# A change to a kernel

A Trainium2 kernel in raw Bass. Each change is traced through the code before it is run; then its result is given, and at the end why.

## The inputs

From the reference program:

~~~python
D_MODEL = 1024
BATCH = 1
SEQ = 256
DEPTH = 2
GRID_W = 64
CTX_LEN = 256
HEAD_DIM = 64
Q_BLOCK = 128
ROPE_THETA = 10000.0
NORM_EPS = 1e-6
GQA_HEADS = 8
GQA_KV_HEADS = 2
NA_HEADS = 4
NA_WIN_R = 8
NA_WIN_C = 16
RWKV_HEADS = 4
RWKV_N = 64
RWKV_W = RWKV_HEADS * RWKV_N
RWKV_DECAY_LORA = 32
RWKV_AAA_LORA = 32
RWKV_GATE_LORA = 64
RWKV_GN_EPS = 64e-5
MLA_HEADS = 4
MLA_Q_LORA = 384
MLA_KV_LORA = 256
MLA_NOPE = 64
MLA_ROPE = 32
MLA_V = 64
N_BRANCH = 4
GQA_W = GQA_HEADS * HEAD_DIM
NA_W = NA_HEADS * HEAD_DIM
MLA_W = MLA_HEADS * MLA_V
BRANCH_WIDTHS = (GQA_W, NA_W, RWKV_W, MLA_W)
MIX_W = GQA_W + NA_W + RWKV_W + MLA_W
IN_SPLITS = (GQA_W, GQA_KV_HEADS * HEAD_DIM, GQA_KV_HEADS * HEAD_DIM, NA_W, NA_W, NA_W,
             RWKV_W, RWKV_W, RWKV_W, MLA_Q_LORA, MLA_KV_LORA, MLA_ROPE, N_BRANCH * D_MODEL)
ALL_PARTS = (0, 1, 2, 3, 4, 5, 6, 7, 8, 9, 10, 11, 12)
KV_PARTS = (1, 2, 4, 5, 7, 8, 10, 11)
DENSE_FF = 2816
N_EXPERTS = 8
TOP_K = 2
EXPERT_FF = 1408
~~~

The reference program's inputs, by name, type and shape:

~~~text
x: float32 [1, 256, 1024]
c: float32 [1, 1024]
ctx: float32 [1, 256, 1024]
c_ctx: float32 [1024]
w_mod: float32 [2, 1024, 6144]
b_mod: float32 [2, 6144]
norm_mix_pre: float32 [2, 1024]
norm_mix_post: float32 [2, 1024]
norm_ffn_pre: float32 [2, 1024]
norm_ffn_post: float32 [2, 1024]
w_in: float32 [2, 1024, 7072]
gqa_q_norm: float32 [2, 64]
gqa_k_norm: float32 [2, 64]
na_rpb: float32 [2, 4, 15, 31]
rwkv_mu_x: float32 [2, 3, 1024]
rwkv_mu_p: float32 [2, 3, 256]
rwkv_w0: float32 [2, 2, 256]
rwkv_w1: float32 [2, 2, 1024, 32]
rwkv_w2: float32 [2, 2, 32, 256]
rwkv_a0: float32 [2, 2, 256]
rwkv_a1: float32 [2, 2, 1024, 32]
rwkv_a2: float32 [2, 2, 32, 256]
rwkv_g1: float32 [2, 2, 1024, 64]
rwkv_g2: float32 [2, 2, 64, 256]
rwkv_k_k: float32 [2, 256]
rwkv_k_a: float32 [2, 256]
rwkv_r_k: float32 [2, 4, 64]
rwkv_ln_w: float32 [2, 256]
rwkv_ln_b: float32 [2, 256]
mla_q_norm: float32 [2, 384]
mla_w_uq: float32 [2, 384, 384]
mla_kv_norm: float32 [2, 256]
mla_w_ukv: float32 [2, 256, 512]
w_branch: float32 [2, 1280, 1024]
w_out: float32 [2, 1024, 1024]
ffn_w_gate: float32 [1, 1024, 2816]
ffn_w_up: float32 [1, 1024, 2816]
ffn_w_down: float32 [1, 2816, 1024]
moe_w_router: float32 [1, 1024, 8]
moe_b_router: float32 [1, 8]
moe_w_gate: float32 [1, 8, 1024, 1408]
moe_w_up: float32 [1, 8, 1024, 1408]
moe_w_down: float32 [1, 8, 1408, 1024]
~~~

## The kernel

This version passes the check below. Parts that the changes do not touch are left out, as marked.

~~~python
import math
from contextlib import ExitStack
import numpy as np
import concourse.bass as bass
from concourse import mybir
F32 = mybir.dt.float32
F16 = mybir.dt.float16
ALU = mybir.AluOpType
ACT = mybir.ActivationFunctionType
AX = mybir.AxisListType
P = 128
D = 1024
SEQ = 256
CTX = 256
TOK = CTX + SEQ
DEPTH = 2
GRID_W = 64
GRID_H = SEQ // GRID_W
KD = D // P
TILES = TOK // P
HEAD = 64
NORM_EPS = 1e-6
GN_EPS = 64e-5
FF = 2816
FFC = FF // P
EXPERTS = 8
EFF = 1408
EFC = EFF // P
CHUNK = 64
LEVELS = 6
DECAY = math.exp(-0.5)
NA_ROWS = 2 * 8 - 1
NA_COLS = 2 * 16 - 1
NEG = -1e30
BRANCH_CHUNKS = (4, 2, 2, 2)
BRANCH_FIRST = (0, 4, 6, 8)
Z_Q, Z_K, Z_NQ, Z_NK, Z_R, Z_RK, Z_RV, Z_LMU, Z_CQ, Z_CKV, Z_KR = 0, 4, 5, 7, 9, 11, 13, 15, 17, 20, 22
Z_CHUNKS = 23
Z_STREAM = ([(Z_Q + i, True) for i in range(4)] + [(Z_K, False)]
# ... lines 40 to 42 left out
SLAB = 8
RING = 4
PARTS = 3
WSCALE = 64.0
UNSCALE = 1.0 / WSCALE
MOD_SLABS = 6 * KD
Z_SLABS = len(Z_STREAM)
Z_EVEN, Z_ODD = (Z_SLABS + 5) // 2, (Z_SLABS + 4) // 2
V_SLABS = 3
MLA_SLABS = 3
MERGE_SLABS = (4 * KD * KD + 10 * KD) // SLAB
OUT_SLABS = KD
FFN_SLABS = 2 * FFC + FFC * KD // SLAB
MOE_SLABS = EXPERTS * (2 * EFC + EFC * KD // SLAB)
LAYER_Z = []
SLABS = 0
for _l in range(DEPTH):
    LAYER_Z.append(SLABS + MOD_SLABS + Z_SLABS + V_SLABS + MLA_SLABS)
    SLABS = LAYER_Z[-1] + MERGE_SLABS + OUT_SLABS + (FFN_SLABS, MOE_SLABS)[_l]
V_BMOD, V_NMPRE, V_NMPOST, V_NFPRE, V_NFPOST = 0, 48, 56, 64, 72
V_MUP, V_QG, V_KG, V_MQ, V_MKV = 80, 86, 87, 88, 91
V_COLS = 93
B_W0, B_A0, B_KK, B_KA, B_RK, B_LNW, B_LNB = 0, 512, 1024, 1280, 1536, 1792, 2048
B_COLS = 2304
C_ID, C_ONES, C_BLK, C_ROT, C_ROTM, C_TRI, C_LEV, C_ROPE, C_EPS, C_LOW, C_FOLD = 0, 128, 256, 384, 512, 640, 1152, 1920, 2944, 2946, 3010
C_COLS = 3012
RW_ORDER = ((0, 1, 2, 3), (1, 0, 3, 2))
CHUNK_ORDER = ((0, 1), (1, 0))
class Steps:
    def __init__(self, eng, sem):
        self.eng, self.sem, self.n = eng, sem, 0
    def did(self, ins):
        ins.then_inc(self.sem, 1)
        self.n += 1
        return ins
    def settle(self):
        if self.n:
            self.eng.wait_ge(self.sem, self.n)
def build(nc, t):
    ctx = ExitStack()
    with ctx:
        def sb(name, cols, dt=F32):
            return ctx.enter_context(nc.sbuf_tensor(name, [P, cols], dt))
        sems = {}
        def S(name):
            if name not in sems:
                sems[name] = ctx.enter_context(nc.semaphore(name))
            return sems[name]
# ... lines 91 to 96 left out
        arena = sb("arena", Z_CHUNKS * TOK + KD * TOK + TILES * 640)[:, :]
        rkv = sb("rkv", TILES * 768)[:, :].rearrange("p (t c) -> p t c", t=TILES)
        kk = sb("kk", TILES * 256)[:, :].rearrange("p (t c) -> p t c", t=TILES)
        state = sb("state", 3 * 256)[:, :].rearrange("p (s j v) -> p s j v", s=3, j=4)
        lor = sb("lor", 2 * TOK)[:, :].rearrange("p (k t) -> p k t", k=2)
        yr = sb("yr", TILES * 256)[:, :].rearrange("p (t c) -> p t c", t=TILES)
        rows = sb("rows", B_COLS)[:, :]
        lora2 = sb("lora2", 512)[:, :]
# ... lines 105 to 115 left out
        bank = [ctx.enter_context(nc.psum_tensor(f"bank{i}", [P, 512], F32))[:, :] for i in range(8)]
        ident = cst[:, C_ID:C_ID + P]
        ones = cst[:, C_ONES:C_ONES + P]
        blk = cst[:, C_BLK:C_BLK + P]
        eps_col = cst[:, C_EPS:C_EPS + 1]
        gn_eps_col = cst[:, C_EPS + 1:C_EPS + 2]
        def tri(i):
            return cst[:, C_TRI + i * P:C_TRI + (i + 1) * P]
        def level(i):
            return cst[:, C_LEV + i * P:C_LEV + (i + 1) * P]
        def rope(i):
            return cst[:, C_ROPE + i * SEQ:C_ROPE + (i + 1) * SEQ]
        zT = arena[:, 0:Z_CHUNKS * TOK].rearrange("p (k t) -> p k t", k=Z_CHUNKS)
        MID = Z_CHUNKS * TOK
        mid = arena[:, MID:MID + KD * TOK].rearrange("p (k t) -> p k t", k=KD)
        VT = MID + KD * TOK
# ... lines 132 to 149 left out
        def cut(n):
            at[0] += n
            return arena[:, at[0] - n:at[0]]
        sw, aa, gg, kd, bb, eL, eN, eX, eA, Bd, Be = (cut(512).rearrange("p (d c) -> p d c", d=2) for _ in range(11))
        fmt_flat = cut(2048)
        fmt = fmt_flat.rearrange("p (q a t) -> p q a t", q=4, a=4)
        am = cut(4096).rearrange("p (u a t) -> p u a t", u=8, a=4)
        ct = cut(2048).rearrange("p (s u t) -> p s u t", s=2, u=8)
        Tm = cut(1024).rearrange("p (u t) -> p u t", u=8)
        TT = cut(1024).rearrange("p (u t) -> p u t", u=8)
        Xs = cut(1024).rearrange("p (u t) -> p u t", u=8)
        m1 = cut(512).rearrange("p (q t) -> p q t", q=4)
        gh = cut(1024).rearrange("p (c x q v) -> p c x q v", c=2, x=2, q=4)
        g0, h0 = gh[:, :, 0], gh[:, :, 1]
        ecol = small[:, 100:108]
        assert at[0] <= VT + TILES * 640
        rhs2, nwu = Xs, Tm
        oo = gg.rearrange("p d c -> p (d c)")
        bonus = rt_[:, 80:88]
        t1, t2 = eN, Bd
# ... lines 170 to 179 left out
        def qs(l):
            return slice(0, TOK) if l < DEPTH - 1 else slice(CTX, TOK)
        def segs(l):
            return [(slice(CTX, TOK), 0)] + ([(slice(0, CTX), 1)] if l < DEPTH - 1 else [])
        def qtiles(l):
            return range(TILES) if l < DEPTH - 1 else range(CTX // P, TILES)
        def units(l):
            return [(tt, h) for tt in qtiles(l) for h in range(16)]
        def unit_q(tt, h):
            c = slice(tt * P, (tt + 1) * P)
            if h < 8:
                return zT[64 * (h // 4):64 * (h // 4) + 64, Z_Q + h % 4, c]
            if h < 12:
                return zT[64 * (h % 2):64 * (h % 2) + 64, Z_NQ + (h - 8) // 2, c]
            return mid[:, h - 12, c]
        def unit_keys(tt):
            return CTX if tt < CTX // P else TOK
        def unit_k(tt, h):
            c = slice(0, unit_keys(tt))
            if h < 8:
                return zT[64 * (h // 4):64 * (h // 4) + 64, Z_K, c]
            if h < 12:
                return zT[64 * (h % 2):64 * (h % 2) + 64, Z_NK + (h - 8) // 2, c]
            return mid[:, 4 + h - 12, c]
        def unit_v(h, j):
            col = 64 * (h // 4) if h < 8 else 128 + 64 * (h - 8) if h < 12 else 384 + 64 * (h - 12)
            return vT[:, j, col:col + 64]
        def scores(u):
            return bank[(0, 1, 5)[u % 3]]
        def attended(u):
            return bank[(4, 7, 6)[u % 3]]
        def unit_scale(h):
            return HEAD ** -0.5 if h < 12 else 96 ** -0.5
        NORMS = [([Z_Q + i], blk, HEAD, [V_QG]) for i in range(4)] + [([Z_K], blk, HEAD, [V_KG]),
                 ([Z_CQ + i for i in range(3)], ones, 384, [V_MQ + i for i in range(3)]),
                 ([Z_CKV + i for i in range(2)], ones, 256, [V_MKV + i for i in range(2)])]
        def norm_cols(l, g):
            return qs(l) if g < 4 or g == 5 else slice(0, TOK)
        def rotations(l):
            gq = [(zT[:, Z_Q + i, CTX:TOK], 0) for i in range(4)] + [(zT[:, Z_K, CTX:TOK], 0)]
            return gq + [(zT[:, Z_KR, CTX:TOK], 1)] + [(mid[:, i, CTX:TOK], 1) for i in range(4)]
        T_LAT = CTX // P
        def out_rounds_before(l, j):
            return j if l == 0 else TILES + max(0, j - CTX // P)
        def has_out(l, j):
            return RW_ORDER[0][j] in qtiles(l)
        def unit_out(tt, h):
            chunk = h // 2 if h < 12 else 8 + (h - 12) // 2
            return slice(64 * (h % 2), 64 * (h % 2) + 64), chunk, slice(tt * P, (tt + 1) * P)
        def fresh_slab(seen, split, blocks):
            seen[0] += blocks
            first = split[0]
            split[0] = max(first, min((seen[0] - 1) // SLAB + PARTS, SLABS))
            return range(first, split[0])
        def post_out(l, which, m):
            w = qs(l).stop - qs(l).start
            if l % 2 and which:
                return bank[4 + m // 2][:, 256 * (m % 2):256 * (m % 2) + 256]
            return bank[4 + m % 4][:, 0:w]
        def post_bank_free(pe, l, which, m):
            if m >= 4:
                pe.wait_ge(S("po_sq"), KD * (2 * l + which) + m - 3)
# ... lines 242 to 254 left out
        def post_sum(pe, l, which):
            q, pc = qs(l), 2 * l + which
            for k in range(KD):
                pe.wait_ge(S("po_sq"), KD * pc + k + 1)
                ins = pe.matmul(bank[0][:, 0:q.stop - q.start], ones, sqy[:, k, q], start=k == 0, stop=k == KD - 1)
            ins.then_inc(S("po_ss"), 1)
# ... lines 261 to 275 left out
        RQ = 2 * 2
        ROUNDS = TILES
        LAYER_VEC_LOADS = 4
# ... lines 279 to 304 left out
        def _(pool):
# ... lines 306 to 309 left out
            pool.wait_ge(S("rel_ev"), 8)
            pool.dma_start(t["scratch"], relrow[0:56, :]).then_inc(S("rel_out"), 16)
            pool.wait_ge(S("rel_out"), 16)
            for l in range(DEPTH):
                if l:
                    pool.wait_ge(S(f"xb{l - 1}"), 1)
                pool.dma_start(mux, t["mux"][l]).then_inc(S("vec_in"), 16)
                pool.dma_start(rows, t["rows"][l:l + 1, :].broadcast_to([P, B_COLS])).then_inc(S("vec_in"), 16)
                pool.dma_start(lora2, t["lora2"][l]).then_inc(S("vec_in"), 16)
                pool.dma_start(lw, t["lw"][l]).then_inc(S("vec_in"), 16)
                for j in range(ROUNDS):
                    rr = l * ROUNDS + j
                    for lev in range(1, LEVELS):
                        for d in range(2):
                            n = (lev - 1) % 2
                            if lev == 1 and d == 0:
                                pool.wait_ge(S("am_done"), 8 * (rr + 1))
                            if lev > 2:
                                pool.wait_ge(S("x_mm"), 10 * rr + 2 * (lev - 3) + d + 1)
                            pool.tensor_tensor(ct[:, n, 4 * d:4 * d + 4, :], am[:, 4 * d:4 * d + 4, 0, :],
                                               level(lev).unsqueeze(1).broadcast_to([P, 4, P]), ALU.mult
                                               ).then_inc(S("ct_done"), 1)
                    pool.wait_ge(S("yt_mm"), 10 * (rr + 1))
                    for d in range(2):
                        pool.tensor_copy(rhs2[:, 4 * d:4 * d + 4, 0:64],
                                         eX[:, d, :].rearrange("p (h c) -> p h c", h=4)).then_inc(S("rhs_left"), 1)
        @block.scalar
        def _(act):
            A = Steps(act, S("act_steps"))
            def rsqrt(out, src, scale, eps, sem):
                A.did(act.activation(out, src, ACT.Ln, bias=eps, scale=scale))
                A.settle()
                act.activation(out, out, ACT.Exp, scale=-0.5).then_inc(sem, 1)
            def rates(rr):
                for n, x in enumerate((sw, aa)):
                    act.wait_ge(S("w_pre"), 2 * rr + n + 1)
                    act.activation(x, x, ACT.Sigmoid).then_inc(S("w_sig"), 1)
            def deviation(no):
                act.wait_ge(S("o_var"), no + 1)
                A.did(act.activation(rt[:, 16:24], rt[:, 16:24], ACT.Ln, scale=1.0 / HEAD, bias=gn_eps_col))
                A.settle()
                act.activation(rt[:, 16:24], rt[:, 16:24], ACT.Exp, scale=-0.5).then_inc(S("o_rs"), 1)
            seen, high = [0], [0]
            def highs(blocks):
                for c in fresh_slab(seen, high, blocks):
                    act.wait_ge(S(f"slab_in{c % RING}"), 16 * (c // RING + 1))
                    if c >= PARTS:
                        act.wait_ge(S("slab_used"), c - PARTS + 1)
                    act.activation(parts[:, c % PARTS, 0], ring[:, c % RING], ACT.Copy, scale=WSCALE).then_inc(S("split_hi"), 1)
# ... lines 359 to 367 left out
            for l in range(DEPTH):
# ... lines 369 to 442 left out
                U = units(l)
# ... lines 444 to 469 left out
                def outputs(j):
                    no = out_rounds_before(l, j)
                    act.wait_ge(S("o_mm"), no + 1)
                    if no:
                        act.wait_ge(S("yr"), no)
                    o4 = oo.rearrange("p (q x c) -> p q x c", q=4, x=2)
                    for x, b in enumerate((7, 3)):
                        act.activation(o4[:, :, x, :], bank[b][:, 0:256].rearrange("p (q c) -> p q c", q=4), ACT.Copy).then_inc(S("o_read"), 1)
                for j in range(ROUNDS):
                    rr = l * ROUNDS + j
                    if j == 0:
                        rates(rr)
                    act.wait_ge(S("cum"), rr + 1)
                    for dst, b, s in ((eX, 0, -DECAY), (eL, 5, -DECAY), (eN, 5, DECAY), (eA, 1, -DECAY)):
                        act.activation(dst, bank[b].rearrange("p (d c) -> p d c", d=2), ACT.Exp, scale=s
                                       ).then_inc(S("decays"), 1)
                    act.wait_ge(S("st"), 2 * rr + l + 1)
                    act.activation(ecol, bank[2][:, 0:8], ACT.Exp, scale=-DECAY).then_inc(S("decays"), 1)
                    if j and has_out(l, j - 1):
                        outputs(j - 1)
                    for i in range(0, RQ, 2):
                        act.wait_ge(S("fm_tr"), RQ * rr + i + 1)
                        act.activation(fmt[:, i], bank[i].rearrange("p (a t) -> p a t", a=4), ACT.Copy
                                       ).then_inc(S("fm_a"), 1)
                    for d in range(2):
                        act.wait_ge(S("t_tr"), 2 * rr + d + 1)
                        act.activation(Tm[:, 4 * d:4 * d + 4], bank[d].rearrange("p (u t) -> p u t", u=4), ACT.Copy
                                       ).then_inc(S("t_ev"), 1)
                    for lev in range(1, LEVELS):
                        for d in range(2):
                            act.wait_ge(S("x_mm"), 10 * rr + 2 * (lev - 1) + d + 1)
                            if lev > 1:
                                act.wait_ge(S("yt_mm"), 10 * rr + 2 * (lev - 2) + d + 1)
                            act.activation(Xs[:, 4 * d:4 * d + 4], bank[2 + d].rearrange("p (u t) -> p u t", u=4),
                                           ACT.Copy).then_inc(S("x_ev"), 1)
                        if lev == 3 and j and has_out(l, j - 1):
                            deviation(out_rounds_before(l, j - 1))
                    act.wait_ge(S("av_mm"), rr + 1)
                    act.activation(rhs2[:, :, 64:128], bank[0].rearrange("p (u c) -> p u c", u=8), ACT.Copy
                                   ).then_inc(S("av_ev"), 1)
                    for d in range(2):
                        act.wait_ge(S("wu_mm"), 2 * rr + d + 1)
                        act.activation(nwu[:, 4 * d:4 * d + 4], bank[2 + d].rearrange("p (u c) -> p u c", u=4),
                                       ACT.Copy, scale=-1.0).then_inc(S("nwu"), 1)
                    act.wait_ge(S("g0_mm"), rr + 1)
                    for c in range(2):
                        act.activation(gh[:, c], bank[(5, 1)[c]].rearrange("p (x q v) -> p x q v", x=2, q=4), ACT.Copy
                                       ).then_inc(S("g0_ev"), 1)
                    if j < ROUNDS - 1:
                        rates(rr + 1)
                outputs(ROUNDS - 1)
                deviation(out_rounds_before(l, ROUNDS - 1))
                for i, tt in enumerate(qtiles(l)):
# ... lines 523 to 526 left out
                for i in range(4 * KD):
# ... lines 528 to 530 left out
                    if i >= 2:
                        act.wait_ge(S("gated"), gi - 1)
                    act.activation(gate_sb[:, i % 2, 0:w], bank[i % 2][:, 0:w], ACT.Sigmoid, scale=UNSCALE).then_inc(S("gate"), 1)
                    highs(BRANCH_CHUNKS[i % 4])
                post_norm(act, highs, l, 0)
# ... lines 536 to 569 left out
        def _(pe):
            slabs = [0]
            def mm(out, lhsT, rhs, start=True, stop=True, skip=False):
                return pe.matmul(out, lhsT, rhs, start=start, stop=stop, skip_group_check=skip)
            def slab():
                n = slabs[0]
                slabs[0] += 1
                pe.wait_ge(S("split_lo"), n + 1)
                return parts[:, n % PARTS]
            def frees_last(ins):
                if slabs[0] > 1:
                    ins.then_inc(S("slab_used"), 1)
# ... lines 582 to 596 left out
            def by_token(out, x_of, w_of, n):
                for k in range(n):
                    mm(out, x_of(0, k), w_of(0, k), k == 0, False)
                    mm(out, x_of(1, k), w_of(0, k), False, False)
                    ins = mm(out, x_of(0, k), w_of(1, k), False, k == n - 1)
                return ins
# ... lines 603 to 608 left out
            for l in range(DEPTH):
# ... lines 610 to 690 left out
                ROT = 2
# ... lines 692 to 746 left out
                def rates(j):
                    for n in range(2):
                        for d in range(2):
                            r0 = 64 * n + 32 * d
                            tile = RW_ORDER[d][j]
                            ins = mm(bank[(0, 1, 2, 4)[2 * n + d]][:, 0:256], lor[r0:r0 + 32, 0, tile * P:(tile + 1) * P], lora2[r0:r0 + 32, 0:256])
                        ins.then_inc(S("w_mm"), 1)
                U8 = [(d, h, 4 * d + h, 2 * d + h // 2, slice(64 * (h % 2), 64 * (h % 2) + 64)) for d in range(2) for h in range(4)]
                def outputs(j):
                    for d, h, u, qq, hh in U8:
                        o = bank[(7, 3)[h % 2]][:, 64 * qq:64 * qq + 64]
                        mm(o, am[:, u, 3], rkv[:, RW_ORDER[d][j], 512 + 64 * h:576 + 64 * h], True, False, True)
                        mm(o, am[:, u, 1], nwu[:, u, 64:128], False, False, True)
                        for s in range(2):
                            c = CHUNK_ORDER[d][s]
                            cs = slice(64 * c, 64 * c + 64)
                            ins = mm(o[cs, :], m1[hh, qq, cs], state[hh, (2 * j + s) % 3, qq], False, s == 1, True)
                    ins.then_inc(S("o_mm"), 1)
                def gates(j):
                    for d in range(2):
                        tile = RW_ORDER[d][j]
                        ins = mm(bank[d][:, 0:256], lor[64 * d:64 * d + 64, 1, tile * P:(tile + 1) * P], lora2[64 * d:64 * d + 64, 256:512])
                    ins.then_inc(S("g_mm"), 1)
                for j in range(ROUNDS):
                    rr = l * ROUNDS + j
                    tau = [RW_ORDER[d][j] for d in range(2)]
                    out = RW_ORDER[0][j] in qtiles(l)
                    def v_of(d, h, rows_=slice(0, P)):
                        return rkv[rows_, tau[d], 512 + 64 * h:576 + 64 * h]
                    if j == 0:
                        rates(j)
                    pe.wait_ge(S("w_pre"), 2 * rr + 2)
                    pe.wait_ge(S("w_sig"), 2 * rr + 1)
                    for b, of in ((0, (0, 2)), (5, (1, 3)), (1, (2, 0))):
                        for d in range(2):
                            mm(bank[b][:, 256 * d:256 * d + 256], tri(of[d]), sw[:, d, :])
                    for qq in range(RQ):
                        ins = mm(bank[2][:, 2 * qq:2 * qq + 2], sw[:, qq // 2, P * (qq % 2):P * (qq % 2) + P],
                                 blk.rearrange("p (c x) -> p c x", c=2)[:, :, 0])
                    ins.then_inc(S("cum"), 1)
                    if j and has_out(l, j - 1):
                        pe.wait_ge(S("m1"), rr)
                        outputs(j - 1)
                    for d in range(2):
                        pe.wait_ge(S("prod"), 2 * rr + d + 1)
                        for hp in range(2):
                            if d and hp and out_rounds_before(l, j):
                                pe.wait_ge(S("o_read"), 2 * out_rounds_before(l, j))
                            for a, x in enumerate((eX, eL, Bd, eN)):
                                ins = pe.transpose(bank[2 * d + hp][:, a * P:(a + 1) * P], x[:, d, P * hp:P * hp + P], ident)
                            ins.then_inc(S("fm_tr"), 1)
                    for d, h, u, qq, hh in U8:
                        if h % 2 == 0:
                            pe.wait_ge(S(("fm_a", "fm_d")[qq % 2]), 2 * rr + qq // 2 + 1)
                        if u >= 4:
                            pe.wait_ge(S("am_done"), 8 * rr + u - 3)
                        elif u == 0:
                            pe.wait_ge(S("decays"), 5 * (rr + 1))
                        b = bank[4 + u % 4]
                        mm(b[:, 0:256], fmt[hh, qq, 2], fmt[hh, qq, 0:2])
                        mm(b[:, 256:512], fmt[hh, qq, 3], fmt[hh, qq, 0:2]).then_inc(S("a_mm"), 1)
                    for d in range(2):
                        pe.wait_ge(S("tt0"), 2 * rr + d + 1)
                        for h in range(4):
                            ins = pe.transpose(bank[d][:, h * P:(h + 1) * P], TT[:, 4 * d + h], ident)
                        ins.then_inc(S("t_tr"), 1)
                    for lev in range(1, LEVELS):
                        for d in range(2):
                            pe.wait_ge(S("ct_done"), 10 * rr + 2 * (lev - 1) + d + 1)
                            if lev == 1:
                                pe.wait_ge(S("t_ev"), 2 * rr + d + 1)
                            else:
                                pe.wait_ge(S("inv"), 10 * rr + 2 * (lev - 2) + d + 1)
                            for h in range(4):
                                ins = mm(bank[2 + d][:, h * P:(h + 1) * P], ct[:, (lev - 1) % 2, 4 * d + h], Tm[:, 4 * d + h])
                            ins.then_inc(S("x_mm"), 1)
                        for d in range(2):
                            pe.wait_ge(S("x_ev"), 10 * rr + 2 * (lev - 1) + d + 1)
                            for h in range(4):
                                u = 4 * d + h
                                if lev < LEVELS - 1:
                                    mm(bank[4 + d][:, h * P:(h + 1) * P], TT[:, u], Xs[:, u])
                                ins = mm(bank[6 + d][:, h * P:(h + 1) * P], Xs[:, u], TT[:, u])
                            ins.then_inc(S("yt_mm"), 1)
                        if lev == 2 and j and has_out(l, j - 1):
                            gates(j - 1)
                    if j and has_out(l, j - 1):
                        pe.wait_ge(S("g_read"), out_rounds_before(l, j - 1) + 1)
                    for d, h, u, qq, hh in U8:
                        ins = mm(bank[0][:, 64 * u:64 * u + 64], am[:, u, 2], v_of(d, h))
                    ins.then_inc(S("av_mm"), 1)
                    pe.wait_ge(S("inv"), 10 * (rr + 1))
                    pe.wait_ge(S("av_ev"), rr + 1)
                    pe.wait_ge(S("rhs_left"), 2 * (rr + 1))
                    for d, h, u, qq, hh in U8:
                        ins = mm(bank[2 + d][:, h * P:(h + 1) * P], TT[:, u], rhs2[:, u])
                        if h == 3:
                            ins.then_inc(S("wu_mm"), 1)
                    pe.wait_ge(S("nwu"), 2 * (rr + 1))
                    for d, h, u, qq, hh in U8:
                        ins = mm(bank[4][hh, qq * P:(qq + 1) * P], nwu[:, u, 0:64], am[:, u, 1])
                    ins.then_inc(S("m1_mm"), 1)
                    pe.wait_ge(S("prod_end"), rr + 1)
                    for d, h, u, qq, hh in U8:
                        for c in range(2):
                            cs, b = slice(64 * c, 64 * c + 64), bank[(5, 1)[c]]
                            mm(b[hh, 64 * qq:64 * qq + 64], nwu[cs, u, 0:64], Be[cs, d, 64 * h:64 * h + 64])
# ... lines 854 to 856 left out
                    ins.then_inc(S("g0_mm"), 1)
                    if j < ROUNDS - 1:
                        pe.wait_ge(S("m1"), rr + 1)
                        pe.wait_ge(S("g0_ev"), 2 * (rr + 1))
                        rates(j + 1)
                    pe.wait_ge(S("g0_ev"), 2 * (rr + 1))
                    for s in range(2):
                        pe.wait_ge(S("st"), 2 * rr + s + l + 1)
                        for d, h, u, qq, hh in U8:
                            ins = mm(bank[6][hh, 256 * s + 64 * qq:256 * s + 64 * qq + 64], g0[hh, CHUNK_ORDER[d][s], qq],
                                     state[hh, (2 * j + s) % 3, qq])
                        ins.then_inc(S("st_mm"), 1)
                outputs(ROUNDS - 1)
                gates(ROUNDS - 1)
                yb = TILES * l
                for i, tt in enumerate(qtiles(l)):
# ... lines 873 to 879 left out
                pe.wait_ge(S("yr_ev"), yb + len(qtiles(l)))
                pe.wait_ge(S("st"), (2 * ROUNDS) * (l + 1) + l + 1)
                for i in range(4 * KD):
                    m, br = divmod(i, 4)
# ... lines 884 to 944 left out
        def _(dve):
            V = Steps(dve, S("vec_steps"))
            vs = S("vec_steps")
            def bc(x, *shape):
                return x.broadcast_to(list(shape))
            seen, low = [0], [0]
            def lows(blocks):
                for c in fresh_slab(seen, low, blocks):
                    dve.wait_ge(S("split_hi"), c + 1)
                    dve.scalar_tensor_tensor(out=parts[:, c % PARTS, 1], in0=ring[:, c % RING], scalar=WSCALE, in1=parts[:, c % PARTS, 0],
                                             op0=ALU.mult, op1=ALU.subtract).then_inc(S("split_lo"), 1)
# ... lines 956 to 967 left out
            for l in range(DEPTH):
# ... lines 969 to 1142 left out
                def rates(j):
                    rr = l * ROUNDS + j
                    for n, (dst, row) in enumerate(((sw, B_W0), (aa, B_A0))):
                        dve.wait_ge(S("w_mm"), 2 * rr + n + 1)
                        for d in range(2):
                            ins = dve.tensor_tensor(dst[:, d], bank[(0, 1, 2, 4)[2 * n + d]][:, 0:256], rows[:, row + 256 * d:row + 256 * d + 256], ALU.add)
                        ins.then_inc(S("w_pre"), 1)
                    dve.wait_ge(S("w_sig"), 2 * rr + 2)
                    if rr:
                        dve.wait_ge(S("prod_end"), rr)
                    V.did(dve.scalar_tensor_tensor(out=kd, in0=aa, scalar=-1.0, in1=bc(rows[:, B_KA:B_KA + 256].unsqueeze(1), P, 2, 256),
                                                   op0=ALU.add, op1=ALU.mult))
                    for d in range(2):
                        V.did(dve.tensor_tensor(bb[:, d], kk[:, RW_ORDER[d][j]], aa[:, d], ALU.mult))
                    V.settle()
                    for d in range(2):
                        V.did(dve.scalar_tensor_tensor(out=kd[:, d], in0=kd[:, d], scalar=1.0, in1=rkv[:, RW_ORDER[d][j], 256:512],
                                                       op0=ALU.add, op1=ALU.mult))
                    V.settle()
                def bonus_of(j):
                    for d in range(2):
                        V.did(dve.tensor_tensor(t1[:, d], rkv[:, RW_ORDER[d][j], 0:256], kd[:, d], ALU.mult))
                    V.settle()
                    V.did(dve.tensor_tensor(t1, t1, bc(rows[:, B_RK:B_RK + 256].unsqueeze(1), P, 2, 256), ALU.mult))
                    V.settle()
                    V.did(dve.tensor_reduce(bonus, t13, AX.X, ALU.add))
                    V.settle()
                def readout(j, part):
                    no = out_rounds_before(l, j)
                    if part == 0:
                        dve.wait_ge(S("o_read"), 2 * (no + 1))
                        V.did(dve.tensor_reduce(rt[:, 24:32], o3, AX.X, ALU.add))
                        V.settle()
                        V.did(dve.scalar_tensor_tensor(out=o3, in0=bc(rt[:, 24:32].unsqueeze(2), P, 8, 64), scalar=-1.0 / HEAD, in1=o3,
                                                       op0=ALU.mult, op1=ALU.add))
                        V.settle()
                    elif part == 1:
                        V.did(dve.tensor_tensor(t13, o3, o3, ALU.mult))
                        V.settle()
                        dve.tensor_reduce(rt[:, 16:24], t13, AX.X, ALU.add).then_inc(S("o_var"), 1)
                    elif part == 2:
                        dve.wait_ge(S("o_rs"), no + 1)
                        V.did(dve.tensor_tensor(o3, o3, bc(rt[:, 16:24].unsqueeze(2), P, 8, 64), ALU.mult))
                        V.settle()
                        V.did(dve.tensor_tensor(o2, o2, bc(rows[:, B_LNW:B_LNW + 256].unsqueeze(1), P, 2, 256), ALU.mult))
                        for d in range(2):
                            V.did(dve.tensor_tensor(t2[:, d].rearrange("p (h c) -> p h c", h=4),
                                                    rkv[:, RW_ORDER[d][j], 512:768].rearrange("p (h c) -> p h c", h=4),
                                                    bc(bonus[:, 4 * d:4 * d + 4].unsqueeze(2), P, 4, 64), ALU.mult))
                        V.settle()
                    elif part == 3:
                        V.did(dve.tensor_tensor(o2, o2, bc(rows[:, B_LNB:B_LNB + 256].unsqueeze(1), P, 2, 256), ALU.add))
                        V.settle()
                        V.did(dve.tensor_tensor(o2, o2, t2, ALU.add))
                        V.settle()
                        dve.wait_ge(S("g_mm"), no + 1)
                        for d in range(2):
                            ins = dve.tensor_tensor(o2[:, d], o2[:, d], bank[d][:, 0:256], ALU.mult)
                        ins.then_inc(S("g_read"), 1)
                    else:
                        dve.wait_ge(S("g_read"), no + 1)
                        for d in range(2):
                            tile = RW_ORDER[d][j]
                            ins = dve.tensor_tensor(yr[:, tile], yr[:, tile], o2[:, d], ALU.add)
                        ins.then_inc(S("yr"), 1)
                        dve.wait_ge(S("yr"), no + 1)
                for j in range(ROUNDS):
                    rr = l * ROUNDS + j
                    tau = [RW_ORDER[d][j] for d in range(2)]
                    out = RW_ORDER[0][j] in qtiles(l)
                    if j == 0:
                        rates(j)
                    dve.wait_ge(S("decays"), 5 * (rr + 1))
                    for d in range(2):
                        dve.tensor_tensor(eX[:, d], eX[:, d], kk[:, tau[d]], ALU.mult)
                        dve.tensor_tensor(eL[:, d], eL[:, d], rkv[:, tau[d], 0:256], ALU.mult)
                        dve.tensor_tensor(Bd[:, d], bb[:, d], eN[:, d], ALU.mult)
                        dve.tensor_tensor(eN[:, d], eN[:, d], kd[:, d], ALU.mult).then_inc(S("prod"), 1)
                    dve.tensor_tensor(Be, bb, eA, ALU.mult)
                    dve.tensor_tensor(eA, eA, kd, ALU.mult).then_inc(S("prod_end"), 1)
                    for i in range(1, RQ, 2):
                        dve.wait_ge(S("fm_tr"), RQ * rr + i + 1)
                        dve.tensor_copy(fmt[:, i], bank[i].rearrange("p (a t) -> p a t", a=4)).then_inc(S("fm_d"), 1)
                    for u in range(8):
                        d = u // 4
# ... lines 1228 to 1231 left out
                        if u % 4 == 3:
# ... lines 1233 to 1236 left out
                            V.settle()
                            dve.tensor_tensor(TT[:, half], TT[:, half], bc(ident.unsqueeze(1), P, 4, P), ALU.add).then_inc(S("tt0"), 1)
                    dve.wait_ge(S("t_ev"), 2 * (rr + 1))
                    for lev in range(1, LEVELS):
                        for d in range(2):
                            half = slice(4 * d, 4 * d + 4)
                            dve.wait_ge(S("yt_mm"), 10 * rr + 2 * (lev - 1) + d + 1)
                            if lev > 1:
                                dve.wait_ge(S("inv"), 10 * rr + 2 * (lev - 2) + d + 1)
                            else:
                                dve.wait_ge(S("tt0"), 2 * rr + d + 1)
                            if lev < LEVELS - 1:
                                dve.tensor_tensor(Tm[:, half], Tm[:, half], bank[4 + d].rearrange("p (u t) -> p u t", u=4), ALU.subtract)
                            dve.tensor_tensor(TT[:, half], TT[:, half], bank[6 + d].rearrange("p (u t) -> p u t", u=4),
                                              ALU.subtract).then_inc(S("inv"), 1)
                        if j and has_out(l, j - 1):
                            readout(j - 1, lev - 1)
                    if out:
                        bonus_of(j)
                    dve.wait_ge(S("m1_mm"), rr + 1)
                    dve.tensor_tensor(m1, bank[4].rearrange("p (q t) -> p q t", q=4), fmt[:, :, 1, :], ALU.add).then_inc(S("m1"), 1)
                    if j < ROUNDS - 1:
                        rates(j + 1)
                    dve.wait_ge(S("g0_ev"), 2 * (rr + 1))
                    for s in range(2):
                        dve.wait_ge(S("st"), 2 * rr + s + l + 1)
# ... lines 1263 to 1397 left out
    for lev in range(LEVELS):
# ... lines 1399 to 1427 left out
def cut_blocks(w):
    r, c = w.shape
    return w.reshape(r // P, P, c // P, P).transpose(0, 2, 1, 3)
def by_output(w):
    b = cut_blocks(w)
    return b.transpose(1, 0, 2, 3).reshape(-1, P, P)
def columns(v):
    return np.ascontiguousarray(np.asarray(v).reshape(-1, P).T)
def padded(w, c):
    out = np.zeros((w.shape[0], c), w.dtype)
    out[:, :w.shape[1]] = w
    return out
def lay_out(i):
    i = {k: np.asarray(v) for k, v in i.items()}
    blocks, vecs, muxs, rows, lora2s, lws, rpbs = [], [], [], [], [], [], []
# ... lines 1443 to 1495 left out
    wr = np.concatenate([i["moe_w_router"][0].reshape(KD, P, EXPERTS).transpose(1, 0, 2).reshape(P, KD * EXPERTS),
                         np.tile(i["moe_b_router"][0][None, :], (P, 1))], 1)
    return {"w": slabs, "vec": np.concatenate(vecs, 1), "mux": np.stack(muxs), "rows": np.stack(rows), "lora2": np.stack(lora2s), "lw": np.stack(lws),
            "rpb": rpb, "sel": sel, "cst": cst, "x": fm, "c2": c2, "wr": wr}
def program(nc, arrays):
    t = {name: nc.dram_tensor(f"in_{name}", a.shape, mybir.dt.from_np(a.dtype), kind="ExternalInput").ap() for name, a in arrays.items()}
    t["scratch"] = nc.dram_tensor("rel_bias", [DEPTH * 4 * 7, GRID_W * GRID_W], F32, kind="Internal").ap()
    t["out"] = nc.dram_tensor("out_0", [P, KD, SEQ], F32, kind="ExternalOutput").ap()
    build(nc, t)
def kernel(**inputs):
    import concourse.bacc as bacc
    from concourse.bass_utils import run_bass_kernel_spmd as run
    nc = bacc.Bacc("TRN2", target_bir_lowering=False, num_devices=1)
    arrays = {name: np.ascontiguousarray(a) for name, a in lay_out(inputs).items()}
    program(nc, arrays)
    r = run(nc, [{f"in_{name}": a for name, a in arrays.items()}], core_ids=[0])
    got = r.results[0]["out_0"]
    return np.ascontiguousarray(got.transpose(2, 1, 0).reshape(1, SEQ, D))
~~~

## The check

Each version is built for the chip and then run in the instruction-level simulator with its race detector on. The run must end, and the outputs must be finite and agree with the reference within bounds. A version can fail by a data race, a semaphore race, a deadlock, NaN or inf, wrong values, a read of memory that it has not written, or a refusal by the build. The simulator fills memory that was never written with NaN and refuses most reads of bytes that still belong to an earlier tile.

## Change 1, to the kernel above

~~~diff
--- before.py
+++ after.py
@@ -163,7 +163,8 @@
         g0, h0 = gh[:, :, 0], gh[:, :, 1]
         ecol = small[:, 100:108]
         assert at[0] <= VT + TILES * 640
-        rhs2, nwu = Xs, Tm
+        rhs2, nwu = ct[:, 1], Tm
+        RATE_BANKS = (1, 5, 0, 7)
         oo = gg.rearrange("p d c -> p (d c)")
         bonus = rt_[:, 80:88]
         t1, t2 = eN, Bd
@@ -322,14 +323,14 @@
                     for lev in range(1, LEVELS):
                         for d in range(2):
                             n = (lev - 1) % 2
-                            if lev == 1 and d == 0:
-                                pool.wait_ge(S("am_done"), 8 * (rr + 1))
+                            if lev == 1:
+                                pool.wait_ge(S("am_done"), 8 * rr + 4 * (d + 1))
                             if lev > 2:
                                 pool.wait_ge(S("x_mm"), 10 * rr + 2 * (lev - 3) + d + 1)
                             pool.tensor_tensor(ct[:, n, 4 * d:4 * d + 4, :], am[:, 4 * d:4 * d + 4, 0, :],
                                                level(lev).unsqueeze(1).broadcast_to([P, 4, P]), ALU.mult
                                                ).then_inc(S("ct_done"), 1)
-                    pool.wait_ge(S("yt_mm"), 10 * (rr + 1))
+                    pool.wait_ge(S("x_mm"), 10 * rr + 8)
                     for d in range(2):
                         pool.tensor_copy(rhs2[:, 4 * d:4 * d + 4, 0:64],
                                          eX[:, d, :].rearrange("p (h c) -> p h c", h=4)).then_inc(S("rhs_left"), 1)
@@ -479,12 +480,13 @@
                     rr = l * ROUNDS + j
                     if j == 0:
                         rates(rr)
-                    act.wait_ge(S("cum"), rr + 1)
-                    for dst, b, s in ((eX, 0, -DECAY), (eL, 5, -DECAY), (eN, 5, DECAY), (eA, 1, -DECAY)):
+                    act.wait_ge(S("cum"), 2 * rr + 1)
+                    for dst, b, s in ((eX, 0, -DECAY), (eL, 2, -DECAY), (eN, 2, DECAY), (eA, 4, -DECAY)):
                         act.activation(dst, bank[b].rearrange("p (d c) -> p d c", d=2), ACT.Exp, scale=s
                                        ).then_inc(S("decays"), 1)
                     act.wait_ge(S("st"), 2 * rr + l + 1)
-                    act.activation(ecol, bank[2][:, 0:8], ACT.Exp, scale=-DECAY).then_inc(S("decays"), 1)
+                    act.wait_ge(S("cum"), 2 * rr + 2)
+                    act.activation(ecol, bank[1][:, 0:8], ACT.Exp, scale=-DECAY).then_inc(S("decays"), 1)
                     if j and has_out(l, j - 1):
                         outputs(j - 1)
                     for i in range(0, RQ, 2):
@@ -511,12 +513,12 @@
                         act.wait_ge(S("wu_mm"), 2 * rr + d + 1)
                         act.activation(nwu[:, 4 * d:4 * d + 4], bank[2 + d].rearrange("p (u c) -> p u c", u=4),
                                        ACT.Copy, scale=-1.0).then_inc(S("nwu"), 1)
+                    if j < ROUNDS - 1:
+                        rates(rr + 1)
                     act.wait_ge(S("g0_mm"), rr + 1)
                     for c in range(2):
                         act.activation(gh[:, c], bank[(5, 1)[c]].rearrange("p (x q v) -> p x q v", x=2, q=4), ACT.Copy
                                        ).then_inc(S("g0_ev"), 1)
-                    if j < ROUNDS - 1:
-                        rates(rr + 1)
                 outputs(ROUNDS - 1)
                 deviation(out_rounds_before(l, ROUNDS - 1))
                 for i, tt in enumerate(qtiles(l)):
@@ -749,9 +751,23 @@
                         for d in range(2):
                             r0 = 64 * n + 32 * d
                             tile = RW_ORDER[d][j]
-                            ins = mm(bank[(0, 1, 2, 4)[2 * n + d]][:, 0:256], lor[r0:r0 + 32, 0, tile * P:(tile + 1) * P], lora2[r0:r0 + 32, 0:256])
+                            ins = mm(bank[RATE_BANKS[2 * n + d]][:, 0:256], lor[r0:r0 + 32, 0, tile * P:(tile + 1) * P], lora2[r0:r0 + 32, 0:256])
                         ins.then_inc(S("w_mm"), 1)
                 U8 = [(d, h, 4 * d + h, 2 * d + h // 2, slice(64 * (h % 2), 64 * (h % 2) + 64)) for d in range(2) for h in range(4)]
+                def sums(j):
+                    rr = l * ROUNDS + j
+                    pe.wait_ge(S("w_pre"), 2 * rr + 2)
+                    pe.wait_ge(S("w_sig"), 2 * rr + 1)
+                    for b, of in ((0, (0, 2)), (2, (1, 3)), (4, (2, 0))):
+                        for d in range(2):
+                            ins = mm(bank[b][:, 256 * d:256 * d + 256], tri(of[d]), sw[:, d, :])
+                    ins.then_inc(S("cum"), 1)
+                    if j:
+                        pe.wait_ge(S("g0_ev"), 2 * rr)
+                    for qq in range(RQ):
+                        ins = mm(bank[1][:, 2 * qq:2 * qq + 2], sw[:, qq // 2, P * (qq % 2):P * (qq % 2) + P],
+                                 blk.rearrange("p (c x) -> p c x", c=2)[:, :, 0])
+                    ins.then_inc(S("cum"), 1)
                 def outputs(j):
                     for d, h, u, qq, hh in U8:
                         o = bank[(7, 3)[h % 2]][:, 64 * qq:64 * qq + 64]
@@ -775,15 +791,7 @@
                         return rkv[rows_, tau[d], 512 + 64 * h:576 + 64 * h]
                     if j == 0:
                         rates(j)
-                    pe.wait_ge(S("w_pre"), 2 * rr + 2)
-                    pe.wait_ge(S("w_sig"), 2 * rr + 1)
-                    for b, of in ((0, (0, 2)), (5, (1, 3)), (1, (2, 0))):
-                        for d in range(2):
-                            mm(bank[b][:, 256 * d:256 * d + 256], tri(of[d]), sw[:, d, :])
-                    for qq in range(RQ):
-                        ins = mm(bank[2][:, 2 * qq:2 * qq + 2], sw[:, qq // 2, P * (qq % 2):P * (qq % 2) + P],
-                                 blk.rearrange("p (c x) -> p c x", c=2)[:, :, 0])
-                    ins.then_inc(S("cum"), 1)
+                        sums(j)
                     if j and has_out(l, j - 1):
                         pe.wait_ge(S("m1"), rr)
                         outputs(j - 1)
@@ -805,13 +813,13 @@
                         b = bank[4 + u % 4]
                         mm(b[:, 0:256], fmt[hh, qq, 2], fmt[hh, qq, 0:2])
                         mm(b[:, 256:512], fmt[hh, qq, 3], fmt[hh, qq, 0:2]).then_inc(S("a_mm"), 1)
-                    for d in range(2):
-                        pe.wait_ge(S("tt0"), 2 * rr + d + 1)
-                        for h in range(4):
-                            ins = pe.transpose(bank[d][:, h * P:(h + 1) * P], TT[:, 4 * d + h], ident)
-                        ins.then_inc(S("t_tr"), 1)
                     for lev in range(1, LEVELS):
                         for d in range(2):
+                            if lev == 1:
+                                pe.wait_ge(S("tt0"), 2 * rr + d + 1)
+                                for h in range(4):
+                                    ins = pe.transpose(bank[d][:, h * P:(h + 1) * P], TT[:, 4 * d + h], ident)
+                                ins.then_inc(S("t_tr"), 1)
                             pe.wait_ge(S("ct_done"), 10 * rr + 2 * (lev - 1) + d + 1)
                             if lev == 1:
                                 pe.wait_ge(S("t_ev"), 2 * rr + d + 1)
@@ -820,6 +828,12 @@
                             for h in range(4):
                                 ins = mm(bank[2 + d][:, h * P:(h + 1) * P], ct[:, (lev - 1) % 2, 4 * d + h], Tm[:, 4 * d + h])
                             ins.then_inc(S("x_mm"), 1)
+                        if lev == LEVELS - 1:
+                            if j and has_out(l, j - 1):
+                                pe.wait_ge(S("g_read"), out_rounds_before(l, j - 1) + 1)
+                            for d, h, u, qq, hh in U8:
+                                ins = mm(bank[0][:, 64 * u:64 * u + 64], am[:, u, 2], v_of(d, h))
+                            ins.then_inc(S("av_mm"), 1)
                         for d in range(2):
                             pe.wait_ge(S("x_ev"), 10 * rr + 2 * (lev - 1) + d + 1)
                             for h in range(4):
@@ -830,11 +844,6 @@
                             ins.then_inc(S("yt_mm"), 1)
                         if lev == 2 and j and has_out(l, j - 1):
                             gates(j - 1)
-                    if j and has_out(l, j - 1):
-                        pe.wait_ge(S("g_read"), out_rounds_before(l, j - 1) + 1)
-                    for d, h, u, qq, hh in U8:
-                        ins = mm(bank[0][:, 64 * u:64 * u + 64], am[:, u, 2], v_of(d, h))
-                    ins.then_inc(S("av_mm"), 1)
                     pe.wait_ge(S("inv"), 10 * (rr + 1))
                     pe.wait_ge(S("av_ev"), rr + 1)
                     pe.wait_ge(S("rhs_left"), 2 * (rr + 1))
@@ -842,11 +851,16 @@
                         ins = mm(bank[2 + d][:, h * P:(h + 1) * P], TT[:, u], rhs2[:, u])
                         if h == 3:
                             ins.then_inc(S("wu_mm"), 1)
-                    pe.wait_ge(S("nwu"), 2 * (rr + 1))
+                    if j < ROUNDS - 1:
+                        rates(j + 1)
                     for d, h, u, qq, hh in U8:
+                        if h == 0:
+                            pe.wait_ge(S("nwu"), 2 * rr + d + 1)
                         ins = mm(bank[4][hh, qq * P:(qq + 1) * P], nwu[:, u, 0:64], am[:, u, 1])
                     ins.then_inc(S("m1_mm"), 1)
                     pe.wait_ge(S("prod_end"), rr + 1)
+                    if j < ROUNDS - 1:
+                        pe.wait_ge(S("w_pre"), 2 * rr + 3)
                     for d, h, u, qq, hh in U8:
                         for c in range(2):
                             cs, b = slice(64 * c, 64 * c + 64), bank[(5, 1)[c]]
@@ -857,8 +871,7 @@
                     ins.then_inc(S("g0_mm"), 1)
                     if j < ROUNDS - 1:
                         pe.wait_ge(S("m1"), rr + 1)
-                        pe.wait_ge(S("g0_ev"), 2 * (rr + 1))
-                        rates(j + 1)
+                        sums(j + 1)
                     pe.wait_ge(S("g0_ev"), 2 * (rr + 1))
                     for s in range(2):
                         pe.wait_ge(S("st"), 2 * rr + s + l + 1)
@@ -866,6 +879,7 @@
                             ins = mm(bank[6][hh, 256 * s + 64 * qq:256 * s + 64 * qq + 64], g0[hh, CHUNK_ORDER[d][s], qq],
                                      state[hh, (2 * j + s) % 3, qq])
                         ins.then_inc(S("st_mm"), 1)
+                pe.wait_ge(S("m1"), ROUNDS * (l + 1))
                 outputs(ROUNDS - 1)
                 gates(ROUNDS - 1)
                 yb = TILES * l
@@ -1145,8 +1159,10 @@
                     for n, (dst, row) in enumerate(((sw, B_W0), (aa, B_A0))):
                         dve.wait_ge(S("w_mm"), 2 * rr + n + 1)
                         for d in range(2):
-                            ins = dve.tensor_tensor(dst[:, d], bank[(0, 1, 2, 4)[2 * n + d]][:, 0:256], rows[:, row + 256 * d:row + 256 * d + 256], ALU.add)
+                            ins = dve.tensor_tensor(dst[:, d], bank[RATE_BANKS[2 * n + d]][:, 0:256], rows[:, row + 256 * d:row + 256 * d + 256], ALU.add)
                         ins.then_inc(S("w_pre"), 1)
+                def keys(j):
+                    rr = l * ROUNDS + j
                     dve.wait_ge(S("w_sig"), 2 * rr + 2)
                     if rr:
                         dve.wait_ge(S("prod_end"), rr)
@@ -1161,11 +1177,11 @@
                     V.settle()
                 def bonus_of(j):
                     for d in range(2):
-                        V.did(dve.tensor_tensor(t1[:, d], rkv[:, RW_ORDER[d][j], 0:256], kd[:, d], ALU.mult))
-                    V.settle()
-                    V.did(dve.tensor_tensor(t1, t1, bc(rows[:, B_RK:B_RK + 256].unsqueeze(1), P, 2, 256), ALU.mult))
-                    V.settle()
-                    V.did(dve.tensor_reduce(bonus, t13, AX.X, ALU.add))
+                        V.did(dve.tensor_tensor(t2[:, d], rkv[:, RW_ORDER[d][j], 0:256], kd[:, d], ALU.mult))
+                    V.settle()
+                    V.did(dve.tensor_tensor(t2, t2, bc(rows[:, B_RK:B_RK + 256].unsqueeze(1), P, 2, 256), ALU.mult))
+                    V.settle()
+                    V.did(dve.tensor_reduce(bonus, t2.rearrange("p d (h c) -> p (d h) c", h=4), AX.X, ALU.add))
                     V.settle()
                 def readout(j, part):
                     no = out_rounds_before(l, j)
@@ -1212,6 +1228,7 @@
                     out = RW_ORDER[0][j] in qtiles(l)
                     if j == 0:
                         rates(j)
+                        keys(j)
                     dve.wait_ge(S("decays"), 5 * (rr + 1))
                     for d in range(2):
                         dve.tensor_tensor(eX[:, d], eX[:, d], kk[:, tau[d]], ALU.mult)
@@ -1249,14 +1266,18 @@
                                 dve.tensor_tensor(Tm[:, half], Tm[:, half], bank[4 + d].rearrange("p (u t) -> p u t", u=4), ALU.subtract)
                             dve.tensor_tensor(TT[:, half], TT[:, half], bank[6 + d].rearrange("p (u t) -> p u t", u=4),
                                               ALU.subtract).then_inc(S("inv"), 1)
-                        if j and has_out(l, j - 1):
+                        if j and has_out(l, j - 1) and lev < LEVELS - 1:
                             readout(j - 1, lev - 1)
+                    if j < ROUNDS - 1:
+                        rates(j + 1)
+                    dve.wait_ge(S("m1_mm"), rr + 1)
+                    dve.tensor_tensor(m1, bank[4].rearrange("p (q t) -> p q t", q=4), fmt[:, :, 1, :], ALU.add).then_inc(S("m1"), 1)
+                    if j and has_out(l, j - 1):
+                        readout(j - 1, LEVELS - 2)
                     if out:
                         bonus_of(j)
-                    dve.wait_ge(S("m1_mm"), rr + 1)
-                    dve.tensor_tensor(m1, bank[4].rearrange("p (q t) -> p q t", q=4), fmt[:, :, 1, :], ALU.add).then_inc(S("m1"), 1)
                     if j < ROUNDS - 1:
-                        rates(j + 1)
+                        keys(j + 1)
                     dve.wait_ge(S("g0_ev"), 2 * (rr + 1))
                     for s in range(2):
                         dve.wait_ge(S("st"), 2 * rr + s + l + 1)
~~~

### Trace

1. Hunks in order.
 - Names: `rhs2` moves from `Xs` to `ct[:, 1]`, and `RATE_BANKS = (1, 5, 0, 7)` is new.
 - Pool: level 1 waits `am_done` per half. The left-half copy waits `x_mm` 10rr+8 instead of `yt_mm` 10(rr+1).
 - Act: `cum` counts two per round. Decays read banks 0, 2, 2, 4 and `ecol` reads bank 1. `rates(rr + 1)` moves before the `g0_mm` wait.
 - PE: `rates` uses banks 1, 5, 0, 7. `sums` is new and runs at j=0 or at the end of the previous round. TT transposes interleave with the level-1 products, and `av` moves inside level 5. `rates(j+1)` follows `wu`. `nwu` waits go per half, and `w_pre` 2rr+3 guards g0. The `g0_ev` wait before `rates` is gone. An `m1` wait precedes the last `outputs`.
 - DVE: `rates` is split into `rates` and `keys`. `bonus_of` uses `t2`. Readout part 4 moves after `m1`, followed by bonus, then keys.

2. `rhs2 = ct[:, 1]`: `ct` is [P, 2, 8, 128], so the view is [P, 8, 128], the same shape as `Xs`. Slot n=(lev-1)%2 is 1 for levels 2 and 4. Does the pool overwrite it while level 4 reads? At rr=0 the pool waits x_mm>=8, which is both halves of level 4. At rr=3 it waits 38. Level 5 reads slot 0. Matmuls complete in program order, so the slot is free.

3. Act's right half, columns 64:128, waits `av_mm`, which PE issues after level 5's x products. The pool's level-4 write to slot 1 was waited by PE through `ct_done`, so that write is ordered too. The two copies use disjoint columns. The next pool write to slot 1 is level 2 of rr+1, behind `am_done` 8(rr+1)+8. Those need `a_mm` of rr+1, issued after `wu` of rr. Both the WAR and the WAW close.

4. Pool level 1, d=0: `am_done` 8rr+4 covers u=0..3, and `am[:, 0:4, 0, :]` is what it reads. PE's own wait `8 * rr + u - 3` confirms one increment per u. The lines that build `am` are left out. For d=1 the wait is 8rr+8. Slot 0's last readers were level 5 of the previous round, before its `wu`.

5. The pool reads `eX` until `rhs_left`. Act rewrites `eX` at `cum` 2(rr+1)+1. PE waited `rhs_left` 2(rr+1) before `wu`, ahead of that sum. Ordered.

6. Transposes at level 1: bank 0, `t_tr` 2rr+1, `t_ev` 2rr+1, x product in bank 2; then bank 1 and bank 3. Could act block the second half? Act does both `t_ev` before any `x_ev`. PE needs no `x_ev` until both x products are issued. `tt0` d=1 needs only DVE, whose u=7 needs `a_mm` already issued. No cycle. Banks 0 to 3 were read through `fm_a`/`fm_d`, waited in the `a_mm` loop up to 2rr+2.

7. `av` in level 5 writes bank 0. With an output round before, `g_read` no+1 is waited; DVE gives it in part 3 after level 4, which needs `g_mm` (PE level 2) and `o_rs` (act level 3). Neither depends on level 5. Without one (j=0, or layer 1 with j up to 2), the last reader of bank 0 is `t_ev`, already waited. Level 5 writes only banks 6 and 7 beside it.

8. PE `rates(j+1)` after `wu`:
 - Bank 1: gates read by DVE, `g_read` waited, or `t_ev`.
 - Bank 5: level-4 `Tm` subtract, before `inv` 10(rr+1), waited.
 - Bank 0: `av_ev` rr+1, waited.
 - Bank 7: level-5 read, also `inv`.
 Act meanwhile reads banks 2 and 3. No shared bank.

9. `m1_mm` in bank 4: the last reader is the level-4 subtract, covered. The `nwu` waits are 2rr+1 at u=0 and 2rr+2 at u=4, matching halves. g0 writes banks 5 and 1 while DVE may still be reading rates. `w_pre` 2rr+3 is exactly n=0 of rr+1, the reads of banks 1 and 5. n=1 reads banks 0 and 7, which g0 leaves alone. In the last round no rates exist and the wait is skipped.

10. `sums(j+1)`, written with rr'=rr+1:
 - Bank 0: `w_pre` 2rr'+2 covers it.
 - Bank 2: act's `nwu` was waited.
 - Bank 4: `m1` rr+1 was waited.
 - Bank 1: `g0_ev` 2rr' is waited just before.
 - `sw`: `w_sig` 2rr'+1 covers it.
 At j=0 of either layer, banks 0 and 1 follow `w_pre`. Act waits 2rr+1 for banks 0, 2, 4 and 2rr+2 for bank 1. Totals are 1 and 2 at rr=0, 15 and 16 at rr=7.

11. Could act, DVE and PE wait in a ring at the round's end? Act: `nwu`, sigmoid of rr+1, g0 copy. DVE: `inv`, rates, m1, part 4, bonus, keys, state. PE: `wu`, rates, m1, g0, sums, state product. The sigmoid needs `w_pre`, which needs `w_mm`, issued before PE waits for `nwu`. `m1` needs `m1_mm`, which needs `nwu`, before act's sigmoid. Keys needs `w_sig` 2rr+4, available before `g0_mm` is wanted. The second sums group needs `g0_ev`, behind nothing later in PE. No ring.

12. Act now writes `eX`, `eL`, `eN`, `eA` of rr+1 while DVE may still be in part 4, bonus or keys. Does any touch them? Part 4 uses `o2` and `yr`. Bonus now uses `t2`=`Bd`, `kd`, `rkv`. Keys use `aa`, `kd`, `bb`, `kk`. The last `t13` use is part 1 at level 2, long before `w_pre`. `eA`'s g0 reads (lines partly left out) precede `sums` on PE. Had bonus stayed in `eN` this would race; the renaming closes it.

13. `Bd`: part 2 writes it and part 3 reads it at level 4; part 4 precedes bonus, and PE's transposes are done. `bonus` of j-1 is read in part 2 before bonus_of(j) writes it. `kd` is read by bonus before keys rewrites it, with a settle between. `sw` and `aa` are rewritten after `w_mm` of rr+1, behind every sums(j) product; `aa` was consumed by the settled keys(j).

14. Readout parts: levels 1 to 4 give parts 0 to 3, and `LEVELS - 2` = 4 is the else branch. At layer 0, act's `outputs(j-1)` in round j, from j=2 on, waits `yr` for j-2, raised in round j-1. After the loop at layer 0, act waits `yr` 3, raised in round 3. Nothing is skipped.

15. `outputs(j)` after `sums(j+1)`: bank 7 held rates, `w_pre` 2rr'+2 was waited; bank 3 held `wu`, `nwu` waited. Transposes into banks 0 to 2 wait `prod`, hence all 5 decays including `ecol` in bank 1; bank 3 waits `o_read`. The last `outputs` waits `m1` 4 or 8. Final gates: banks 0 and 1 free by `av_ev` and `g0_ev`.

16. First `rates(0)` of a layer newly writes banks 5 and 7, where attention's `scores` and `attended` also live. The old version wrote banks 0, 1, 2 and 4, also attention banks. PE's waits there are left out, so bank 7 stays unconfirmed. It is the one place the printed lines do not close.

17. Weighing: no fault was found in the printed lines. The riskiest new access is g0 into banks 5 and 1 behind early rates, closed by `pe.wait_ge(S("w_pre"), 2 * rr + 3)`. The next is early decays over `eN`, closed by moving bonus to `t2`. The forecast is a pass, with a residual risk of a bank 7 race at layer entry.

Verdict before the run: it passes the check (chance of passing: 84 in 100).

### Result

The version passed the check.

## Why change 1 passed

A near version failed with a data race:

~~~text
RaceCondition: Single-core race (core 0)
WRITE(arena) without proper synchronization with prior op READ(arena) which is DVE instruction #622, but this WRITE is only synchronized with DVE instructions through #618.
Prior Instruction I-25040 : DVE TensorReduce wait:S[vec_steps]>=228 out=[dt.float32@small_set+92:[[108, 128], [1, 8]]] in=[dt.float32@arena_set+3072:[[18432, 128], [64, 8], [1, 64]]] op=AluOpType.add axis=AxisListType.X  update:S[vec_steps]++1
Current Instruction I-2462 : ACT Activation out=[dt.float32@arena_set+3072:[[18432, 128], [1, 512]]] in=[dt.float32@bank2_set:[[512, 128], [1, 512]], 0, 0.6065306597126334, 0] func=ActivationFunctionType.Exp  update:S[decays]++1
~~~

From that version to this one:

~~~diff
--- before.py
+++ after.py
@@ -1178,9 +1178,9 @@
                 def bonus_of(j):
                     for d in range(2):
-                        V.did(dve.tensor_tensor(t1[:, d], rkv[:, RW_ORDER[d][j], 0:256], kd[:, d], ALU.mult))
-                    V.settle()
-                    V.did(dve.tensor_tensor(t1, t1, bc(rows[:, B_RK:B_RK + 256].unsqueeze(1), P, 2, 256), ALU.mult))
-                    V.settle()
-                    V.did(dve.tensor_reduce(bonus, t13, AX.X, ALU.add))
+                        V.did(dve.tensor_tensor(t2[:, d], rkv[:, RW_ORDER[d][j], 0:256], kd[:, d], ALU.mult))
+                    V.settle()
+                    V.did(dve.tensor_tensor(t2, t2, bc(rows[:, B_RK:B_RK + 256].unsqueeze(1), P, 2, 256), ALU.mult))
+                    V.settle()
+                    V.did(dve.tensor_reduce(bonus, t2.rearrange("p d (h c) -> p (d h) c", h=4), AX.X, ALU.add))
                     V.settle()
                 def readout(j, part):
~~~

The easiest thing to break was the scratch of `bonus_of`. Before the change, bonus ran ahead of DVE's `rates(j + 1)`. PE's `w_pre` wait before the sums therefore also covered bonus, whose steps are settled. Now `rates(j + 1)` and `m1` come first and bonus runs after them. Before the first group of `sums(j+1)`, whose `cum` releases the four wide decays, PE waits `m1`, `w_pre` and `w_sig`, and none of these covers bonus; the `g0_ev` wait before the second group does not either. Act can then pass `cum` and run the next round's decays while DVE is still in bonus.

Those decays write `eX`, `eL`, `eN` and `eA`. The passing version computes bonus in `t2`, which is `Bd`. No printed Act line writes `Bd`, and its next DVE rewrite is later in the same stream, after a settle and a `decays` wait.

The near version used `t1`, which is `eN`. Its message shows exactly this pair: a DVE TensorReduce add over eight groups of 64, and an Act Exp reading bank2 with scale +0.6065, which is `DECAY`. Among the decays only `(eN, 2, DECAY)` has that source and sign. The Act write was ordered only through DVE #618, not the reduce, #622. The rule is the checker's, from the message: an overwrite must be ordered after the earlier read.

On a chip. No chip run of this version is shown, and a pass in the simulator leaves that open.

The trace in hindsight. The forecast was right. Step 12 decided it, naming bonus in `eN` as the race that the renaming closes; the near run shows that race.

False: step 7, "Level 5 writes only banks 6 and 7 beside it". Its x products also write banks 2 and 3, harmlessly, ahead of `av`.

Step 16's "the one place" is also false: at j=0 `sums` writes banks 2 and 4, whose earlier users lie in left-out lines.

Steps 4, 12 and 16 touch left-out lines: the `am` build, the `eA` reads and the waits at layer entry. The pass settles these doubts for the checker only.

To carry over. When a producer's signal is moved ahead of other work on the same engine, list the buffers that work still uses and check whether another engine, released by the earlier signal, overwrites them.
